# A change to a kernel

A Trainium2 kernel in raw Bass. Each change is traced through the code before it is run; then its result is given, and at the end why.

## The inputs

From the reference program:

~~~python
D_MODEL = 1024
BATCH = 1
SEQ = 512
DEPTH = 2
CHUNK = 64
N_A_LAYERS = DEPTH // 2
N_B_LAYERS = DEPTH - N_A_LAYERS
A_HEADS = 8
A_KEY_DIM = 128
A_VAL_DIM = D_MODEL // A_HEADS
A_FORGET_DIM = A_HEADS * A_KEY_DIM
A_IN_DIM = 2 * A_FORGET_DIM + 2 * D_MODEL
B_HEADS = 16
B_HEAD_DIM = D_MODEL // B_HEADS
B_DIM = B_HEADS * B_HEAD_DIM
B_PAST_CHUNKS = 8
B_BAND = (B_PAST_CHUNKS + 1) * CHUNK
REL_CLIP = 256
N_REL = REL_CLIP + CHUNK
FFN_DIM = -(-8 * D_MODEL // (3 * 256)) * 256
NORM_EPS = 1e-6
N_MOD = 6
MASK_VALUE = -1e30
MIN_FORGET = 1e-30
DEPTH_2 = 1
D_INNER = D_MODEL
M_WIDTH = D_INNER // 2
M_HEADS = 4
M_HEAD_DIM = M_WIDTH // M_HEADS
H_WIDTH = D_INNER - M_WIDTH
H_GROUPS = 8
HYENA_ORDER = 2
N_DIR = 2
CHUNK_2 = 128
FILTER_EMB = 33
FILTER_HIDDEN = 64
N_SIN = 3
DECAY_TARGET = 1e-2
FAST_DECAY_PCT = 0.3
SLOW_DECAY_PCT = 1.5
D_FF = 4 * D_MODEL
N_GATE = 2 * N_DIR * M_HEADS
EPS = 1e-6
OFF_MQ = 0
OFF_MK = OFF_MQ + M_WIDTH
OFF_HV = OFF_MK + M_WIDTH
def setup_inputs(seed=0):
    out = dict(first_inputs(seed))
    for name, value in second_inputs(seed + 1).items():
        if name != "x":
            out[name + "_2"] = value
    return out
def setup_inputs(seed=0):
    import zlib
    import numpy as np
    out = dict(_drawn_inputs(seed))
    spreads = {}
    factors = {'norm_mix': 6.774,
     'norm_ffn': 4.657,
     'a_out_norm': 7.838,
     'kv_norm': 8.0,
     'b_rel_bias': 2.927}
    for name, (base, spread) in spreads.items():
        noise = np.random.default_rng([zlib.crc32(name.encode()), seed]).standard_normal(out[name].shape)
        drawn = base * np.exp(spread * noise) if base else spread * noise
        out[name] = __import__('jax').numpy.asarray(drawn.astype(out[name].dtype))
    for name, factor in factors.items():
        out[name] = (out[name] * factor).astype(out[name].dtype)
    return out
~~~

## The kernel

This version passes the check below. Parts that the changes do not touch are left out, as marked.

~~~python
import itertools
import math
from contextlib import ExitStack
import concourse.bass as bass
from concourse import mybir
F32 = mybir.dt.float32
F32R = mybir.dt.float32r
I8 = mybir.dt.int8
ALU = mybir.AluOpType
ACT = mybir.ActivationFunctionType
AX = mybir.AxisListType
P = 128
SEQ = 512
D = 1024
KC = D // P
TB = SEQ // P
# ... lines 17 to 23 left out
M_HEADS = 4
HW = 512
D_FF = 4 * D
FH = 64
FE = 33
# ... lines 29 to 39 left out
VEC = {}
_at = 0
for _n, _w in VEC_ORDER:
    VEC[_n] = (_at, _at + _w)
    _at += _w
NVEC = _at
FFN_CH = FFN // P
MLP_CH = D_FF // P
FFN_G = FFN_CH // 2
MLP_G = MLP_CH // 2
M_DIRECT = 8
# ... lines 51 to 56 stand in the diff
    def w(label, n, mods=0):
        for i in range(n):
            s.append(("W", label, i))
            s.extend([("M",)] * mods)
# ... lines 61 to 69 stand in the diff
    left = [32]
    def ffn(layer):
# ... lines 72 to 103 left out
HEAD_START = [16, 35, 46, 58, 70, 90, 101, 114, 125]
def plan_heads():
    at = {}
    for h in range(A_HEADS):
        first, gap = HEAD_START[h], HEAD_START[h + 1] - HEAD_START[h]
# ... lines 109 to 135 left out
MOD_POINTS = [(M_DIRECT, 2), (M_POOLED, 5), (24, 6), (52, 13), (NM, NVMOD)]
# ... lines 137 to 143 left out
def plan_outputs():
    first, ready, frees, used = {}, [], [], {}
    places, before, last = [], [], {}
    count = {"act": 0, "dve": 0}
    events = [0]
    def out(label, n, who, share=1, slots=(), banks=None):
        first.setdefault(label, len(ready))
        for i in range(n):
            if i % share == 0:
                count[who] += 1
            frees.append((who, count[who]))
            places.append(banks[i % len(banks)] if banks else len(places) % 4)
            before.append(last.get(places[-1]))
            last[places[-1]] = len(places) - 1
            events[0] += 1
            ready.append(events[0])
            if slots and (i + 1) % (n // len(slots)) == 0:
                used[W_AT[slots[(i + 1) // (n // len(slots)) - 1]]] = events[0]
    def part(slot):
# ... lines 163 to 171 stand in the diff
    for label, i in A_SLOTS:
        if label == "p0":
# ... lines 174 to 216 left out
FIRST, READY, FREES, USED, PLACE, BEFORE = plan_outputs()
# ... lines 218 to 231 left out
NG = 4
MRING = 6
MLP_SUM = 5
FROM_NORM = {"mix0": 0, "ffn0": 8, "kv": 16, "mix1": 24, "ffn1": 32}
def build(nc, A, stop=None):
    hi_ring, raw_ring = 2, 3
    ctx = ExitStack()
    with ctx:
        def sb(name, shape, dt=F32):
            return ctx.enter_context(nc.sbuf_tensor(name, shape, dt))
        def sem(name):
            return ctx.enter_context(nc.semaphore(name))
# ... lines 244 to 249 left out
        g_hi = sb("g_hi", [P, NG, SEQ], F32R)
        g_lo = sb("g_lo", [P, NG, SEQ], F32R)
        H = sb("H", [P, KC, SEQ])
        vec = sb("vec", [P, NVEC])
# ... lines 254 to 267 left out
        scr = sb("scr", [P, 8, SEQ])
# ... lines 269 to 277 left out
        class Arena:
            def __init__(self, at=0):
                self.at = at
            def __call__(self, words):
                a = self.at
                self.at += words
                assert self.at <= pool_words, self.at
                return pool[:, a:a + words]
        def view(ap, *dims):
# ... lines 287 to 294 stand in the diff
        f_a = view(ar(4 * SEQ), 4, SEQ)
# ... lines 296 to 307 stand in the diff
        a_v = view(ar(TB * D), TB, D)
        a_y = view(ar(KC * SEQ), KC, SEQ)
        a_gate = view(ar(4 * SEQ), 4, SEQ)
        a_q = view(ar(2 * SEQ), 2, SEQ)
        a_k = view(ar(2 * SEQ), 2, SEQ)
# ... lines 313 to 317 left out
        ar = Arena()
# ... lines 319 to 321 left out
        ar = Arena()
# ... lines 323 to 333 left out
        ar = Arena()
# ... lines 335 to 357 left out
        ar = Arena(M_HEADS * SEQ)
# ... lines 359 to 365 left out
        spec_dram = nc.dram_tensor("spectra", (2, 2, TB, P, HW), F32).ap()
# ... lines 367 to 369 left out
        mod_sum, mod_col, acol_done = sem("mod_sum"), sem("mod_col"), sem("acol_done")
        product = sem("product")
        free = {"act": sem("out_free_act"), "dve": sem("out_free_dve")}
        gfree = {"act": sem("gram_free_act"), "dve": sem("gram_free_dve")}
        gram_ready = sem("gram_ready")
        vec_in, filt_in, x_in, mask_in, rel_in0, rel_in1, m_in = (
            sem(x) for x in ("vec_in", "filt_in", "x_in", "mask_in", "rel_in0", "rel_in1", "m_in"))
        rel_in = [rel_in0, rel_in1]
        rel_ready, mask_ready, taps_in = sem("rel_ready"), sem("mask_ready"), sem("taps_in")
        w4_in, row_done, row_out = sem("w4_in"), sem("row_done"), sem("row_out")
        const_ready = sem("const_ready")
        cact_ready, lb_d, lb_e, lb_ready = sem("cact_ready"), sem("lb_d"), sem("lb_e"), sem("lb_ready")
        h_upd, sq_done, sq_add = sem("h_upd"), sem("sq_done"), sem("sq_add")
        n_col, n_root, n_diag, n_bc = (sem(x) for x in ("n_col", "n_root", "n_diag", "n_bc"))
        u_t, u_h, u_l = sem("u_t"), sem("u_h"), sem("u_l")
# ... lines 385 to 392 stand in the diff
            sem(x) for x in ("at_s", "at_sc", "at_mx", "at_e", "at_p", "at_tr", "at_pt", "at_v"))
        cv_y, cv_q, tr_done, tr_ev = (sem(x) for x in ("cv_y", "cv_q", "tr_done", "tr_ev"))
        ml_sum = sem("ml_sum")
        mg_q, mg_e, mg_l, mg_rows, mg_tr, mg_cc, mg_em = (
            sem(x) for x in ("mg_q", "mg_e", "mg_l", "mg_rows", "mg_tr", "mg_cc", "mg_em"))
        ml_mb, ml_a, ml_w, ml_m, ml_s, ml_p, ml_num, ml_nev, ml_den, ml_rd, ml_bc, ml_h, ml_sq, ml_bf = (
            sem(x) for x in ("ml_mb", "ml_a", "ml_w", "ml_m", "ml_s", "ml_p", "ml_num", "ml_nev", "ml_den", "ml_rd",
                             "ml_bc", "ml_h", "ml_sq", "ml_bf"))
        ml_g = sem("ml_g")
        ml_col, ml_root, ml_diag, ml_nbc, ml_y = (sem(x) for x in ("ml_col", "ml_root", "ml_diag", "ml_nbc", "ml_y"))
        sp_in = [sem("sp_in0"), sem("sp_in1")]
        hy_y, hy_sq, hy_rs, hy_rt, hy_n, hy_tr, hy_yf = (
            sem(x) for x in ("hy_y", "hy_sq", "hy_rs", "hy_rt", "hy_n", "hy_tr", "hy_yf"))
        out_done = sem("out_done")
        p_col, p_mean, p_sq = (sem(x) for x in ("p_col", "p_mean", "p_sq"))
# ... lines 408 to 410 left out
        def vcol(name, i=0):
            return vec[:, VEC[name][0] + i:VEC[name][0] + i + 1]
# ... lines 413 to 418 left out
        def free_of(n):
            who, value = FREES[n]
            return free[who], value
# ... lines 422 to 431 left out
        def finished(name, c):
            first = {"ffn0": "wo0", "kv": f"fo0_{FFN_G - 1}", "ffn1": "wo1", "final": f"fo1_{FFN_G - 1}", "post2": "wo2",
# ... lines 434 to 445 left out
        def o_ready(pc):
            return (g_l, G_O + pc + 1) if pc < 4 else (u_l, U_O + pc - 3)
        def left_half(ap, m):
            return ap.rearrange("p (n two m) -> p n two m", two=2, m=m)[:, :, 0, :]
        def right_half(ap, m):
            return ap.rearrange("p (n two m) -> p n two m", two=2, m=m)[:, :, 1, :]
# ... lines 452 to 460 stand in the diff
                if s >= raw_ring:
                    kind, n = where[s - raw_ring]
                    if kind == "W":
                        sp.wait_ge(lo_done, n + 1)
                    elif n < M_ROWS:
                        sp.wait_ge(row_done, n + 1)
                    else:
                        sp.wait_ge(*summed(n))
                if item[0] == "W":
                    src = A["wts"][W_SOURCE[w]]
                    where.append(("W", w))
                    w += 1
                else:
                    src = A["wts"][M_SOURCE + m]
# ... lines 475 to 482 left out
        def _(pl):
            links = [0]
            def link(ins):
                ins.then_inc(plink, 1)
                links[0] += 1
                pl.wait_ge(plink, links[0])
            def sum_mods():
                pl.wait_ge(u_l, U_FFN0 + KC)
                for m in range(M_POOLED, NM):
                    s = M_STREAM[m]
                    src = raw[s % raw_ring]
# ... lines 494 to 497 left out
                    link(pl.tensor_tensor(src[:, 0:512], src[:, 0:512], src[:, 512:1024], ALU.add))
                    if m >= MRING:
                        pl.wait_ge(mod_sum, m - MRING + 1)
                    pl.tensor_tensor(macc[:, m % MRING, :], src[:, 0:256], src[:, 256:512], ALU.add).then_inc(m_pooled, 1)
            pl.memset(zcol[:, 0:1], 0.0).then_inc(const_ready, 1)
# ... lines 503 to 514 stand in the diff
            pl.wait_ge(u_l, U_MIX1 + KC)
            for h in range(B_HEADS):
                if h >= 4:
                    pl.wait_ge(at_sc, pair_event(h - 4, TB - 1) + 1)
                pl.dma_start(b_T[:, h % 4, :], A["rel"][h]).then_inc(rel_in[h % 2], 16)
# ... lines 520 to 524 left out
            pl.dma_start(m_tri, A["tri"]).then_inc(m_in, 16)
            pl.dma_start(m_sel[0:M_HEADS, :, :], A["sel"]).then_inc(m_in, 16)
# ... lines 527 to 567 left out
        def _(pe):
            events = [0]
            def three(out, lh, ll, rh, rl, start, stop):
                pe.matmul(out, lh, rh, start=start, stop=False, skip_group_check=True)
                pe.matmul(out, lh, rl, start=False, stop=False, skip_group_check=True)
                return pe.matmul(out, ll, rh, start=False, stop=stop, skip_group_check=True)
            def complete(mm, n=None, slot=None):
                mm.then_inc(product, 1)
                events[0] += 1
                assert n is None or READY[n] == events[0], (n, READY[n], events[0])
                assert slot is None or USED[slot] == events[0], (slot, USED[slot], events[0])
            def claim(n):
                if BEFORE[n] is not None:
                    pe.wait_ge(*free_of(BEFORE[n]))
                return bank[PLACE[n]]
# ... lines 583 to 599 left out
            def row_mod(m):
                s = M_STREAM[m]
                src = raw[s % raw_ring]
                pe.wait_ge(cact_ready, 1)
                pe.wait_ge(raw_in[s % raw_ring], 16 * (s // raw_ring + 1))
                for k in range(KC):
                    mm = pe.matmul(bank[6][0:1, 256 * m:256 * (m + 1)], cact[:, k:k + 1], src[:, k * 256:(k + 1) * 256],
                                   start=(m == 0 and k == 0), stop=(k == KC - 1), skip_group_check=True)
                mm.then_inc(row_done, 1)
# ... lines 609 to 617 left out
            def slot_std(label, i, first, count, nout=2, hook=None):
                w, hi, lo = weights(label, i)
                banks = [claim(first + j) for j in range(nout)]
# ... lines 621 to 631 left out
            def slot_tok(label, i, first, count, hook=None):
                w, hi, lo = weights(label, i)
# ... lines 634 to 648 left out
            def slot_four(label, i, first, hi_src, lo_src, ready, start=True, stop=True):
                w, hi, lo = weights(label, i)
# ... lines 651 to 664 left out
            def slot_out(label, g, first, gcount):
                w, hi, lo = weights(label, g)
# ... lines 667 to 675 left out
            def mlp_slot(g):
                w, hi, lo = weights("mi", g)
                banks = [claim(FIRST[f"mi{g}"] + j) for j in range(2)]
# ... lines 679 to 694 left out
            def norm(name):
                n = NORM[name]
                pe.wait_ge(sq_add, 8 * (MAIN[name] + 1))
                if n:
# ... lines 699 to 705 stand in the diff
                    n = 2 * i + x
# ... lines 707 to 755 stand in the diff
            for j in range(1, 5):
                sin_block(0, j, u_low, lambda k: (u_l, k + 1))
            mod_columns(2)
            mod_columns(3)
            cos_part(1, u_high, lambda k: (u_l, 4 + k + 1), W_AT[("spec", 0)])
# ... lines 761 to 857 left out
            def query_steps(i):
                w, hi, lo = weights("qq", i)
                banks = [claim(FIRST["qq"] + 2 * i + j) for j in range(2)]
# ... lines 861 to 869 left out
            def out_steps(i):
                w, hi, lo = weights("wo1", i)
                banks = [claim(FIRST["wo1"] + 2 * i + j) for j in range(2)]
# ... lines 873 to 965 left out
            for what in range(2):
                for d in range(2):
                    for j in range(TB):
                        c = (what * 8 + d * TB + j) * M_HEADS
                        rows = (gs if what == 0 else gt)[0:M_HEADS, d, j * P:(j + 1) * P]
# ... lines 971 to 973 left out
            def bound(h, d):
                b = 4 + 2 * h + d if h < 2 else 0
                pe.matmul(bank[b][:, :], m_sel[0:M_HEADS, h, :], gi[0:M_HEADS, d, :], start=True, stop=True).then_inc(ml_mb, 1)
# ... lines 977 to 992 left out
            def gate_steps():
                for h in range(M_HEADS):
                    w, hi, lo = weights("mo", h // 2)
# ... lines 996 to 1014 left out
                        fill(1)
# ... lines 1016 to 1030 stand in the diff
                        o = m_off[d][i]
                        mm = pe.matmul(bank[4 + d][:, a:z], m_v[:, i, h * P:(h + 1) * P], m_w[:, 2 * (h % 2) + d, o:o + z - a],
                                       start=(i == order[0]), stop=(i == order[-1]), skip_group_check=True)
                    mm.then_inc(ml_num, 1)
                if h + 2 < M_HEADS:
                    if h:
                        pe.wait_ge(ml_a, 2 * (h + 2))
# ... lines 1038 to 1042 left out
                else:
                    pe.wait_ge(ml_a, 4)
# ... lines 1045 to 1081 left out
            for o in (0, 1):
                for table, f in FORWARD:
                    if table == "a":
                        w, hi, lo = None, hi_c, lo_c
                    else:
                        w, hi, lo = weights("dft", 2 * o + 1)
# ... lines 1088 to 1097 left out
                first = FIRST[f"iy{o}"]
# ... lines 1099 to 1112 left out
                w, hi, lo = weights("dft", 2 * o + 2)
# ... lines 1114 to 1124 left out
            def out_slot(i):
                w, hi, lo = weights("wo2", i)
                banks = [claim(FIRST["wo2"] + 2 * i + j) for j in range(2)]
# ... lines 1128 to 1192 left out
        def _(act):
            fed = [0]
            def feed(upto):
                while fed[0] <= min(upto, NW - 1):
                    w = fed[0]
                    s = W_STREAM[w]
                    act.wait_ge(raw_in[s % raw_ring], 16 * (s // raw_ring + 1))
                    if PREV[w] is not None:
                        act.wait_ge(product, USED[PREV[w]])
                    act.activation(w_hi[RING[w]][:, :], raw[s % raw_ring][:, :], ACT.Copy).then_inc(hi_done, 1)
                    fed[0] += 1
            def ahead(label, i):
                feed(W_AT[(label, i)] + hi_ring - 1)
            def read(n):
                act.wait_ge(product, READY[n])
                return bank[PLACE[n]]
# ... lines 1209 to 1216 left out
            def root(n):
                act.wait_ge(n_col, n + 1)
                scale = 1.0 / P if 1 <= n <= A_HEADS else 1.0 / D
                act.activation(rt[:, 0:TB], bank[6][:, 0:TB], ACT.Sqrt, bias=zcol[:, 1:2], scale=scale).then_inc(n_root, 1)
            def upper_u(name, count, shift, reuse, between=None):
                fp = FROM_NORM[name]
                for c in range(KC):
                    act.wait_ge(u_t, fp + c + 1)
                    act.wait_ge(product, reuse(c))
                    act.activation(u_hi[:, c, :], tn[c % 4], ACT.Identity, bias=shift(c)).then_inc(u_h, 1)
                    if between and c % 2:
                        between(c // 2)
            def modulated(name, count, scale, shift, reuse, between=None):
                act.wait_ge(mod_col, shift + 1)
                upper_u(name, count, lambda c: mcol(shift, c), reuse, between)
            act.wait_ge(vec_in, 16)
            act.wait_ge(const_ready, 4)
# ... lines 1234 to 1246 stand in the diff
                dst = g_hi[:, t, :] if o == 0 else u_hi[:, 4 + t, :]
                act.activation(dst, tap_sum[t], ACT.Copy).then_inc(g_h if o == 0 else u_h, 1)
            def upper_dif(o, t):
                act.wait_ge(*free_of(FIRST[f"taps{o}"] + 2 * t + 1) if t else (tap_done, 2 * o + 2))
                dst = u_hi[:, t, :] if o == 0 else g_hi[:, t, :]
                act.activation(dst, tap_dif[t], ACT.Copy).then_inc(u_h if o == 0 else g_h, 1)
            half = 0
            def spectrum(o, f):
# ... lines 1255 to 1263 stand in the diff
                else:
                    act.activation(st, b[:, :], ACT.Copy, scale=2.0 / (2 * SEQ)).then_inc(spec_ev, 1)
                    half += 1
                    act.wait_ge(spec_ev, half)
# ... lines 1268 to 1306 stand in the diff
                        root(1 + h)
                    if kind == "out":
# ... lines 1309 to 1453 left out
            def middle_tap(n, c, count):
                act.wait_ge(*free_of(n))
                act.activation(cv[:, count % 2, :], cx[:, count % 2, :], ACT.Identity, bias=vcol("conv_b", c),
                               scale=vcol("conv_w", 20 + c)).then_inc(cv_y, 1)
# ... lines 1458 to 1460 left out
            for i in range(4):
                ahead("mqk", i)
                for c in (2 * i, 2 * i + 1):
                    if c >= 2:
                        act.wait_ge(cv_q, c - 1)
                    middle_tap(FIRST["mqk"] + c, c, c)
                for c in (2 * i, 2 * i + 1):
                    query_key(c)
                if i == 0:
# ... lines 1470 to 1475 stand in the diff
                    act.activation(gt[0:M_HEADS], gt[0:M_HEADS], ACT.Ln, bias=onec[0:M_HEADS, 0:1]).then_inc(mg_l, 1)
            def weights_of(h, d):
                act.wait_ge(ml_a, 2 * h + d + 1)
# ... lines 1479 to 1609 left out
        def _(dve):
            links = [0]
            def link(ins):
                ins.then_inc(vlink, 1)
                links[0] += 1
                dve.wait_ge(vlink, links[0])
            fed = [0]
            def take_mods(point):
                sums, vectors = MOD_POINTS[point]
                dve.wait_ge(mod_sum, sums)
                for e in range(MOD_POINTS[point - 1][1] if point else 0, vectors):
# ... lines 1621 to 1623 left out
                    if e in SCALES:
                        idx, gain = SCALES[e]
                        dve.wait_ge(mod_col, e + 1)
                        dve.scalar_tensor_tensor(acol[:, idx * KC:(idx + 1) * KC], modc[:, e * KC:(e + 1) * KC], 1.0, vcols(gain),
                                                 ALU.add, ALU.mult).then_inc(acol_done, 1)
                dve.wait_ge(mod_col, vectors)
            def feed(upto):
                while fed[0] <= min(upto, NW - 1):
                    w = fed[0]
                    dve.wait_ge(hi_done, w + 1)
                    dve.tensor_tensor(w_lo[RING[w]][:, :], raw[W_STREAM[w] % raw_ring][:, :], w_hi[RING[w]][:, :].bitcast(F32),
                                      ALU.subtract).then_inc(lo_done, 1)
                    fed[0] += 1
            def ahead(label, i):
                feed(W_AT[(label, i)] + hi_ring - 1)
            def read(n):
                dve.wait_ge(product, READY[n])
                return bank[PLACE[n]]
# ... lines 1642 to 1650 stand in the diff
                if c == 0:
                    if name == "mlp_pre2":
                        dve.wait_ge(n_col, NORM["post2"] + 1)
                    elif name == "mlp_post2":
                        dve.wait_ge(p_col, 1)
                    elif NORM[name]:
                        dve.wait_ge(n_col, NORM[name])
                    dve.tensor_copy(ssum, sq[0]).then_inc(sq_add, 1)
                else:
                    dve.wait_ge(sq_add, 8 * k + c)
                    dve.tensor_tensor(ssum, ssum, sq[c % 2], ALU.add).then_inc(sq_add, 1)
            def sums(name):
                for c in range(KC):
                    add_square(name, c)
# ... lines 1665 to 1673 left out
            def normalised(name, n, count, gain, shift=None):
# ... lines 1675 to 1677 left out
                def lower(c):
                    dve.wait_ge(u_h, count + c + 1)
                    hi = u_hi[:, c, :].bitcast(F32)
# ... lines 1681 to 1697 left out
            def residual(first, c, gate, before):
# ... lines 1699 to 1701 left out
                dve.scalar_tensor_tensor(H[:, c, :], b[:, :], mcol(gate, c), H[:, c, :], ALU.mult, ALU.add).then_inc(free["dve"], 1)
            def sum_mod(m, k):
                s = M_STREAM[m]
                src, acc = raw[s % raw_ring], macc[:, m % MRING, :]
                if k == 0:
# ... lines 1707 to 1710 left out
                    dve.tensor_scalar(acc, src[:, 0:256], cact[:, 0:1], None, ALU.mult).then_inc(m_step, 1)
                else:
                    dve.wait_ge(m_step, (KC - 1) * M_STEPPED.index(m) + k)
# ... lines 1714 to 1719 stand in the diff
            link(dve.reciprocal(lbt[:, 2, :], lbt[:, 1, :]))
            link(dve.tensor_tensor(lbt[:, 3, :], lbt[:, 1, :], lbt[:, 2, :], ALU.mult))
            link(dve.tensor_tensor(lbt[:, 4, :], lbt[:, 3, :], lbt[:, 3, :], ALU.subtract))
            link(dve.tensor_scalar(lbt[:, 5, :], lbt[:, 4, :], -1.0, 1.0, ALU.mult, ALU.add))
            link(dve.tensor_scalar(lbt[:, 6, :], lbt[:, 5, :], -1.0, None, ALU.mult))
# ... lines 1725 to 1734 stand in the diff
                    link(dve.tensor_scalar(k, k, -ROUND, None, ALU.add))
# ... lines 1736 to 1788 stand in the diff
                    sum_mod(m, x)
            dve.wait_ge(mod_sum, M_ROWS)
            factors(0)
            for m in range(M_DIRECT - 2, M_DIRECT):
                for x in range(KC):
                    sum_mod(m, x)
# ... lines 1795 to 1802 stand in the diff
                lb, oml, noml = (lbt[:, x, h:h + 1] for x in (4, 5, 6))
                f, k = a_tot[:, h % 2, :], a_k[:, h % 2, :]
                dve.wait_ge(*free_of(FIRST[f"zf{h}"]))
                link(dve.tensor_scalar(f, zf, oml, lb, ALU.mult, ALU.add))
# ... lines 1807 to 1809 left out
                dve.tensor_scalar(k, zf, 1.0, noml, ALU.subtract, ALU.mult).then_inc(a_keys, 1)
# ... lines 1811 to 2016 left out
            def outer_taps(n, c, count):
# ... lines 2018 to 2022 left out
                dve.scalar_tensor_tensor(y[:, 0:SEQ - 1], x[:, 1:SEQ], vec[:, w + 40 + c:w + 40 + c + 1], y[:, 0:SEQ - 1],
                                         ALU.mult, ALU.add).then_inc(cv_d, 1)
# ... lines 2025 to 2027 left out
            rows = [x[0:M_HEADS] for x in (gi, gf, gt, gs)]
# ... lines 2029 to 2031 left out
            for i in range(4):
                ahead("mqk", i)
                if i:
                    for c in (2 * i, 2 * i + 1):
                        scaled_conv(FIRST["mqk"] + c, c)
                for c in (2 * i, 2 * i + 1):
                    outer_taps(FIRST["mqk"] + c, c, c)
# ... lines 2039 to 2044 stand in the diff
                        link(dve.tensor_copy(gf[0:M_HEADS, d, :], g_all[64 * d + 32:64 * d + 32 + M_HEADS, :]))
                    dve.scalar_tensor_tensor(r_t, r_f, -1.0, r_f, ALU.mult, ALU.max).then_inc(mg_q, 1)
                if i == 2:
                    dve.wait_ge(mg_l, 1)
                    link(dve.scalar_tensor_tensor(r_f, r_f, 0.0, r_t, ALU.min, ALU.subtract))
# ... lines 2050 to 2052 left out
                if i == 3:
# ... lines 2054 to 2057 left out
                    dve.tensor_tensor(r_t, r_t, r_i, ALU.add).then_inc(mg_rows, 1)
# ... lines 2059 to 2089 left out
            ahead("mo", 0)
            dve.wait_ge(mg_cc, 2)
            for h in range(M_HEADS):
# ... lines 2093 to 2098 stand in the diff
                link(dve.reciprocal(m_rd[:, 0:8], m_dd[:, 0:8]))
                for d in range(2):
# ... lines 2101 to 2105 left out
                dve.tensor_tensor(m_h[:, h, :], scr[:, 2, :], bank[6][:, :], ALU.mult)
                link(dve.tensor_tensor(scr[:, 3, :], scr[:, 3, :], bank[7][:, :], ALU.mult))
# ... lines 2108 to 2115 stand in the diff
            for h in range(M_HEADS):
                dve.wait_ge(og_done, h + 1)
                dve.tensor_tensor(m_h[:, h, :], m_h[:, h, :], m_og[:, h, :], ALU.mult).then_inc(ml_g, 1)
            for i in range(6):
# ... lines 2120 to 2137 left out
                if i == 3:
                    for k in range(4):
                        lower_g(G_Z[0] + k, h_tok[0][:, k, :])
            for o in (0, 1):
                def lower_product(f, o=o):
                    lower_u(U_Y[o] + 2 * f, f, h_t[:, 2 + 2 * (f % 2), :])
                    lower_u(U_Y[o] + 2 * f + 1, 4 + f, h_t[:, 3 + 2 * (f % 2), :])
# ... lines 2145 to 2150 stand in the diff
                    dve.wait_ge(sp_in[f % 2], 32 * (e // 2 + 1))
                    dve.wait_ge(*free_of(FIRST[f"fa{o}_{f}"]))
                    b = read(FIRST[f"fb{o}_{f}"])
# ... lines 2154 to 2160 left out
                    dve.wait_ge(*free_of(FIRST[f"fb{o}_{f}"]))
                    dve.tensor_tensor(yc, aa, bb, ALU.subtract)
                    ins = dve.tensor_tensor(ys, ab, ba, ALU.add)
                    if f == 0:
                        link(ins)
                        dve.tensor_copy(yc[0:1, :], aa[0:1, :])
# ... lines 2167 to 2173 stand in the diff
                    for h in range(M_HEADS):
                        lower_g(G_M + h, m_h[:, h, :])
                for j in range(TB):
                    x = h_tok[o + 1][:, j, :]
                    dve.tensor_tensor(x, read(FIRST[f"iy{o}"] + j)[:, :], x, ALU.mult).then_inc(free["dve"], 1)
# ... lines 2179 to 2270 left out
W_SOURCE, PACKED = [], []
# ... lines 2272 to 2276 left out
M_SOURCE = len(PACKED)
def pack(inputs):
# ... lines 2279 to 2327 left out
    def rows(w, g):
        return by_rows(w[256 * g:256 * (g + 1)], 2)
    def slot(label, i):
# ... lines 2331 to 2349 left out
        src = {"wo0": f["a_w_out"][0], "kk": kv[:, :D], "qq": f["b_w_q"][0], "wo1": f["b_w_o"][0], "mqk": w2, "mo": w2[:, 3072:],
# ... lines 2351 to 2387 left out
def kernel(**inputs):
# ... lines 2389 to 2392 left out
    arrays, A = {}, {}
    for name, a in pack(inputs).items():
        a = np.ascontiguousarray(a)
        arrays[f"in_{name}"] = a
        A[name] = nc.dram_tensor(f"in_{name}", a.shape, mybir.dt.from_np(a.dtype), kind="ExternalInput").ap()
    A["out"] = nc.dram_tensor("out", (D, SEQ), F32, kind="ExternalOutput").ap()
# ... lines 2399 to 2401 left out
~~~

## The check

Each version is built for the chip and then run in the instruction-level simulator with its race detector on. The run must end, and the outputs must be finite and agree with the reference within bounds. A version can fail by a data race, a semaphore race, a deadlock, NaN or inf, wrong values, a read of memory that it has not written, or a refusal by the build. The simulator fills memory that was never written with NaN and refuses most reads of bytes that still belong to an earlier tile.

## Change 1, to the kernel above

~~~diff
--- before.py
+++ after.py
@@ -51,6 +51,7 @@
 M_HOOKED = 12
 M_POOLED = M_DIRECT + M_HOOKED
 M_ROWS = 2
+TAP_ORDER = (1, 2, 3, 0)
 M_STEPPED = list(range(M_ROWS, M_POOLED))
 def plan_stream():
     s = []
@@ -61,9 +62,8 @@
     def one(label, i, mods=0):
         s.append(("W", label, i))
         s.extend([("M",)] * mods)
-    s.extend([("M",)] * M_ROWS)
-    one("spec", 0, 1)
-    one("spec", 1, M_DIRECT - M_ROWS - 1)
+    one("spec", 0, M_ROWS)
+    one("spec", 1, M_DIRECT - M_ROWS)
     for idx, (label, i) in enumerate(A_SLOTS):
         one(label, i, 1 if 1 <= idx <= M_HOOKED else 0)
     w("wo0", 4)
@@ -163,9 +163,9 @@
         events[0] += 1
         used[W_AT[slot]] = events[0]
     out("filt", 6, "dve")
-    out("taps0", 2 * TB, "dve", banks=(4, 5))
+    out("taps0", 2 * TB, "dve", banks=(0, 1, 2, 3))
+    out("taps1", 2 * TB, "dve", banks=(4, 5))
     out("cosp0", 4, "act", banks=(0, 1, 2, 3))
-    out("taps1", 2 * TB, "dve", banks=(4, 5))
     out("sinp0", 5, "act", banks=(0, 1, 2, 3))
     out("cosp1", 4, "act", slots=[("spec", 0)], banks=(0, 1, 2, 3))
     out("sinp1", 5, "act", slots=[("spec", 1)], banks=(0, 1, 2, 3))
@@ -287,8 +287,8 @@
             letters = "abcd"[:len(dims)]
             return ap.rearrange(f"p ({' '.join(letters)}) -> p {' '.join(letters)}", **dict(zip(letters, dims)))
         ar = Arena()
-        f_w1 = ar(FH)
-        f_w2 = view(ar(2 * FH), 2, FH)
+        f_w1 = view(ar(2 * FH), 2, FH)
+        f_w2 = view(ar(4 * FH), 2, 2, FH)
         f_w4 = ar(4 * HW)
         f_z = ar(SEQ)
         f_h = view(ar(3 * SEQ), 3, SEQ)
@@ -296,12 +296,11 @@
         f_bias = ar(2 * HW)
         win = view(ar(TB * HW), TB, HW)
         tap = view(ar(4 * HW), 4, HW)
-        spec_st = view(ar(2 * HW), 2, HW)
+        spec_st = view(ar(4 * HW), 4, HW)
         spec_ny = ar(HW)
-        f_wd = ar(2 * HW)
         tap_sum = [tap[:, t, :] for t in range(TB)]
         tap_dif = [scr[:, 2 + t, :] for t in range(TB)]
-        f_row = scr[0:1, 1, :]
+        f_row = f_z[0:1, :]
         m_row = scr[0:1, 7, :]
         masks = ar(NLEV * P)
         ar = Arena()
@@ -385,8 +384,9 @@
         g_h, g_l = sem("g_h"), sem("g_l")
         vlink, plink = sem("vlink"), sem("plink")
         f_red, f_sin, tap_done, f_ws = sem("f_red"), sem("f_sin"), sem("tap_done"), sem("f_ws")
+        f_dup = sem("f_dup")
         spec_ev = sem("spec_ev")
-        spec_out = [sem("spec_out0"), sem("spec_out1")]
+        spec_out = [sem(f"spec_out{x}") for x in range(4)]
         a_keys, a_qf, a_lvl, a_os, a_yd, a_gated = (sem(x) for x in ("a_keys", "a_qf", "a_lvl", "a_os", "a_yd", "a_gated"))
         sg_done = sem("sg_done")
         at_s, at_sc, at_mx, at_e, at_p, at_tr, at_pt, at_v = (
@@ -452,9 +452,11 @@
         @block.sync
         def _(sp):
             sp.dma_start(vec[:, :], A["vec"]).then_inc(vec_in, 16)
-            sp.dma_start(f_w1[0:FE, :], A["filt_w1"]).then_inc(filt_in, 16)
+            for x in range(2):
+                sp.dma_start(f_w1[0:FE, x, :], A["filt_w1"]).then_inc(filt_in, 16)
             sp.dma_start(f_z[0:FE, :], A["filt_z"]).then_inc(filt_in, 16)
-            sp.dma_start(f_w2[0:FH, :, :], A["filt_w23"]).then_inc(filt_in, 16)
+            for x in range(2):
+                sp.dma_start(f_w2[0:FH, :, x, :], A["filt_w23"]).then_inc(filt_in, 16)
             where = []
             w = m = 0
             for s, item in enumerate(STREAM):
@@ -503,12 +505,35 @@
             pl.memset(zcol[:, 1:2], EPS).then_inc(const_ready, 1)
             pl.memset(onec[:, :], 1.0).then_inc(const_ready, 1)
             pl.memset(ones[:, :], 1.0).then_inc(const_ready, 1)
-            pl.wait_ge(filt_in, 16 * 3)
-            pl.dma_start(f_w4[0:FH, :], A["filt_w4"]).then_inc(w4_in, 16)
+            pl.wait_ge(filt_in, 16 * 5)
+            for x in range(2):
+                pl.dma_start(f_w4[x * FH:(x + 1) * FH, :], A["filt_w4"]).then_inc(w4_in, 16)
             pl.dma_start(win, A["window"]).then_inc(taps_in, 16)
             pl.dma_start(f_bias[0:1, :], A["filt_bias"]).then_inc(taps_in, 16)
             pl.dma_start(ident[:, :], A["ident"]).then_inc(taps_in, 16)
             pl.dma_start(masks, A["masks"]).then_inc(mask_in, 16)
+            pl.wait_ge(const_ready, 4)
+            pl.wait_ge(w4_in, 32)
+            for x, op in ((0, ALU.add), (1, ALU.subtract)):
+                rows = slice(x * FH, (x + 1) * FH)
+                if x:
+                    pl.wait_ge(f_ws, x)
+                pl.tensor_tensor(f_w4[rows, 0:2 * HW], f_w4[rows, 0:2 * HW], f_w4[rows, 2 * HW:4 * HW], op).then_inc(f_ws, 1)
+            pl.wait_ge(taps_in, 16 * 3)
+            pl.wait_ge(f_ws, 2)
+            for o in (0, 1):
+                first = FIRST[f"taps{o}"]
+                if o:
+                    pl.wait_ge(tap_done, 2)
+                a, b = tap_sum[0][0:1, :], tap_dif[0][0:1, :]
+                bias = f_bias[0:1, o * HW:(o + 1) * HW]
+                pl.wait_ge(*free_of(first + 1))
+                link(pl.tensor_tensor(f_row, a, b, ALU.add))
+                link(pl.tensor_scalar(f_row, f_row, 0.5, None, ALU.mult))
+                pl.tensor_tensor(a, f_row, bias, ALU.add).then_inc(tap_done, 1)
+                pl.wait_ge(tap_done, 2 * o + 1)
+                pl.tensor_tensor(b, f_row, bias, ALU.add).then_inc(tap_done, 1)
+            pl.wait_ge(tap_done, 4)
             pl.wait_ge(mask_in, 16)
             pl.tensor_copy(a_mask, masks.rearrange("p (l t) -> p l t", l=NLEV)).then_inc(mask_ready, 1)
             sum_mods()
@@ -699,7 +724,7 @@
                     pe.wait_ge(*released(n - 1))
                 norm_cols(n, ssum)
                 norm_bc(n)
-            pe.wait_ge(filt_in, 16 * 3)
+            pe.wait_ge(filt_in, 16 * 5)
             pe.wait_ge(const_ready, 4)
             for i in range(3):
                 for x in range(2):
@@ -707,49 +732,53 @@
                     b = claim(n)
                     c = x * SEQ // 2
                     if i == 0:
-                        mm = pe.matmul(b[0:FH, 0:SEQ // 2], f_w1[0:FE, :], f_z[0:FE, c:c + SEQ // 2], start=True, stop=True)
+                        mm = pe.matmul(b[:, 0:SEQ // 2], f_w1[0:FE, :, :], f_z[0:FE, c:c + SEQ // 2], start=True, stop=True)
                     else:
                         pe.wait_ge(f_sin, n - 1)
-                        mm = pe.matmul(b[0:FH, 0:SEQ // 2], f_w2[0:FH, i - 1, :], f_h[0:FH, i - 1, c:c + SEQ // 2], start=True, stop=True)
+                        mm = pe.matmul(b[:, 0:SEQ // 2], f_w2[0:FH, i - 1, :, :], f_h[0:FH, i - 1, c:c + SEQ // 2], start=True, stop=True)
                     complete(mm, n)
-                if i:
-                    row_mod(i - 1)
-            def taps(o):
-                for t in range(TB):
-                    for x, w4 in ((0, f_w4), (1, f_wd)):
-                        n = FIRST[f"taps{o}"] + 2 * t + x
-                        b = claim(n)
-                        complete(pe.matmul(b[:, :], f_h[0:FH, 2, t * P:(t + 1) * P], w4[0:FH, o * HW:(o + 1) * HW],
-                                           start=True, stop=True), n)
-            def cos_part(o, src, ready, slot=None):
+            def taps(o, t):
+                n = FIRST[f"taps{o}"] + 2 * t
+                banks = [claim(n), claim(n + 1)]
+                for x in range(2):
+                    rows = slice(x * FH, (x + 1) * FH)
+                    complete(pe.matmul(banks[x][:, :], f_h[rows, 2, t * P:(t + 1) * P], f_w4[rows, o * HW:(o + 1) * HW],
+                                       start=True, stop=True), n + x)
+            def cos_part(o, src, ready, slot=None, between=None):
                 _, hi, lo = weights("spec", 0)
                 first = FIRST[f"cosp{o}"]
                 banks = [claim(first + j) for j in range(4)]
                 sh, sl = src
-                for k in range(4):
-                    pe.wait_ge(*ready(k))
+                for x, k in enumerate(TAP_ORDER):
+                    pe.wait_ge(*ready(x))
                     for j in range(4):
                         c = k * 512 + j * P
-                        mm = three(banks[j][:, :], hi[:, c:c + P], lo[:, c:c + P], sh[:, k, :], sl[:, k, :], k == 0, k == 3)
-                        if k == 3:
+                        mm = three(banks[j][:, :], hi[:, c:c + P], lo[:, c:c + P], sh[:, k, :], sl[:, k, :], x == 0, x == 3)
+                        if x == 3:
                             complete(mm, first + j, slot if j == 3 else None)
+                    if between:
+                        between(x)
             def sin_block(o, j, src, ready, slot=None):
                 _, hi, lo = weights("spec", 1)
                 n = FIRST[f"sinp{o}"] + j
                 b = claim(n)
                 sh, sl = src
-                for k in range(4):
-                    pe.wait_ge(*ready(k))
+                for x, k in enumerate(TAP_ORDER):
+                    pe.wait_ge(*ready(x))
                     c = k * 512 + max(j - 1, 0) * P
-                    mm = three(b[:, :], hi[:, c:c + P], lo[:, c:c + P], sh[:, k, :], sl[:, k, :], k == 0, k == 3)
+                    mm = three(b[:, :], hi[:, c:c + P], lo[:, c:c + P], sh[:, k, :], sl[:, k, :], x == 0, x == 3)
                 complete(mm, n, slot)
             g_all4, u_low, u_high = (g_hi, g_lo), (u_hi[:, 0:4, :], u_lo[:, 0:4, :]), (u_hi[:, 4:8, :], u_lo[:, 4:8, :])
             pe.wait_ge(f_sin, 6)
             pe.wait_ge(f_ws, 2)
-            taps(0)
+            pe.wait_ge(taps_in, 16 * 3)
+            for t in range(TB):
+                taps(0, t)
+            row_mod(0)
+            taps(1, 0)
+            row_mod(1)
+            cos_part(0, g_all4, lambda k: (g_l, k + 1), between=lambda x: x < TB - 1 and taps(1, x + 1))
             row_columns()
-            cos_part(0, g_all4, lambda k: (g_l, k + 1))
-            taps(1)
             sin_block(0, 0, g_all4, lambda k: (g_l, k + 1))
             pe.wait_ge(sq_add, 8)
             norm_cols(0, ssum)
@@ -1016,15 +1045,15 @@
             head_scores(0)
             fill(2)
             for h in range(M_HEADS):
+                if 2 <= h + 1 < M_HEADS:
+                    pe.wait_ge(ml_a, 2 * (h + 1) + 1)
+                    bound(h + 1, 1)
                 pe.wait_ge(ml_p, 8 * (h + 1))
                 if h:
                     pe.wait_ge(ml_nev, 2 * h)
                 else:
                     pe.wait_ge(ml_a, 2)
                 for d in range(2):
-                    if d and 2 <= h + 1 < M_HEADS:
-                        pe.wait_ge(ml_a, 2 * (h + 1) + 1)
-                        bound(h + 1, 1)
                     order = range(TB) if d == 0 else range(TB - 1, -1, -1)
                     for i in order:
                         a, z = (i * P, SEQ) if d == 0 else (0, (i + 1) * P)
@@ -1234,13 +1263,13 @@
             act.activation(cact[:, :], vcols("c"), ACT.Silu).then_inc(cact_ready, 1)
             act.wait_ge(lb_d, 1)
             act.activation(lbt[:, 1, :], lbt[:, 0, :], ACT.Exp).then_inc(lb_e, 1)
-            act.wait_ge(filt_in, 16 * 3)
+            act.wait_ge(filt_in, 16 * 5)
             act.dma_start(H[:, :, :], A["x"].rearrange("(c p) t -> p c t", p=P)).then_inc(x_in, 16)
             for i in range(3):
                 for x in range(2):
                     c = x * SEQ // 2
                     act.wait_ge(f_red, 2 * i + x + 1)
-                    act.activation(f_h[0:FH, i, c:c + SEQ // 2], f_a[0:FH, 3, c:c + SEQ // 2], ACT.Sin).then_inc(f_sin, 1)
+                    act.activation(f_h[:, i, c:c + SEQ // 2], f_a[:, 3, c:c + SEQ // 2], ACT.Sin).then_inc(f_sin, 1)
             feed(0)
             def upper_sum(o, t):
                 act.wait_ge(*free_of(FIRST[f"taps{o}"] + 2 * t) if t else (tap_done, 2 * o + 1))
@@ -1255,9 +1284,9 @@
                 nonlocal half
                 n = FIRST[f"cosp{o}"] + f if f < TB else FIRST[f"sinp{o}"] + 1 + f - TB
                 e = 8 * o + f
-                if e >= 2:
-                    act.wait_ge(spec_out[e % 2], 16 * (e // 2))
-                st = spec_st[:, e % 2, :]
+                if e >= 4:
+                    act.wait_ge(spec_out[e % 4], 16 * (e // 4))
+                st = spec_st[:, e % 4, :]
                 b = read(n)
                 if f % TB:
                     act.activation(st, b[:, :], ACT.Copy, scale=2.0 / (2 * SEQ)).then_inc(free["act"], 1)
@@ -1268,39 +1297,39 @@
                     src, scale = (b[0:1, :], 1.0 / (2 * SEQ)) if f == 0 else (spec_ny[0:1, :], 1.0)
                     act.activation(st[0:1, :], src, ACT.Copy, scale=scale).then_inc(free["act"], 1)
                 act.wait_ge(free["act"], FREES[n][1])
-                act.dma_start(spec_dram[o, f // TB, f % TB], st).then_inc(spec_out[e % 2], 16)
+                act.dma_start(spec_dram[o, f // TB, f % TB], st).then_inc(spec_out[e % 4], 16)
             def nyquist(o):
                 n = FIRST[f"sinp{o}"]
                 act.activation(spec_ny[0:1, :], read(n)[0:1, :], ACT.Copy, scale=1.0 / (2 * SEQ)).then_inc(free["act"], 1)
                 act.wait_ge(free["act"], FREES[n][1])
-            for t in range(TB):
+            for t in TAP_ORDER:
                 upper_sum(0, t)
-                if t:
-                    upper_dif(0, t - 1)
-            upper_dif(0, TB - 1)
+            for t in TAP_ORDER:
+                upper_dif(0, t)
+            feed(1)
             act.wait_ge(row_done, M_ROWS)
             act.activation(m_row, bank[6][0:1, :], ACT.Copy).then_inc(row_out, 1)
-            feed(1)
             squares("mix0", H)
+            for t in TAP_ORDER:
+                upper_sum(1, t)
             for f in range(TB):
                 spectrum(0, f)
-            for t in range(TB):
-                upper_sum(1, t)
             nyquist(0)
             act.wait_ge(product, READY[FIRST["sinp0"]])
-            for t in range(TB):
+            for t in TAP_ORDER:
                 upper_dif(1, t)
             root(0)
             for f in range(TB, 2 * TB):
                 spectrum(0, f)
             for f in range(TB):
                 spectrum(1, f)
-            feed(2)
+                if f == 1:
+                    feed(2)
             nyquist(1)
             modulated("mix0", U_MIX0, SC1_0, SH1_0, lambda c: READY[FIRST["sinp0"] + 4] if c < 4 else READY[FIRST["sinp1"]],
                       lambda x: spectrum(1, TB + x))
-            act.wait_ge(spec_out[0], 16 * 8)
-            act.wait_ge(spec_out[1], 16 * 8)
+            for x in range(4):
+                act.wait_ge(spec_out[x], 16 * 4)
             def do(events):
                 for kind, h, step in events:
                     if kind == "columns":
@@ -1470,6 +1499,7 @@
                     act.wait_ge(*free_of(FIRST["mgate"]))
                     act.activation(g_all, g_all, ACT.Identity, bias=vcol("b_gates")).then_inc(mg_b, 1)
                 if i == 1:
+                    ahead("mqk", 2)
                     act.wait_ge(mg_q, 1)
                     act.activation(gt[0:M_HEADS], gt[0:M_HEADS], ACT.Exp, scale=-1.0).then_inc(mg_e, 1)
                     act.wait_ge(mg_e, 1)
@@ -1642,9 +1672,10 @@
             def lower_u(n, k, src):
                 dve.wait_ge(u_h, n + 1)
                 dve.tensor_tensor(u_lo[:, k, :], src, u_hi[:, k, :].bitcast(F32), ALU.subtract).then_inc(u_l, 1)
-            def lower_g(n, src):
+            def lower_g(n, src, at=None):
+                at = n % NG if at is None else at
                 dve.wait_ge(g_h, n + 1)
-                dve.tensor_tensor(g_lo[:, n % NG, :], src, g_hi[:, n % NG, :].bitcast(F32), ALU.subtract).then_inc(g_l, 1)
+                dve.tensor_tensor(g_lo[:, at, :], src, g_hi[:, at, :].bitcast(F32), ALU.subtract).then_inc(g_l, 1)
             def add_square(name, c):
                 k = MAIN[name]
                 dve.wait_ge(sq_done, 8 * k + c + 1)
@@ -1714,6 +1745,9 @@
                     ins = dve.scalar_tensor_tensor(acc, src[:, k * 256:(k + 1) * 256], cact[:, k:k + 1], acc, ALU.mult, ALU.add)
                     ins.then_inc(m_hooked if k == KC - 1 else m_step, 1)
             dve.wait_ge(vec_in, 16)
+            for name in ("filt_b", "filt_fr"):
+                a, z = VEC[name]
+                dve.tensor_copy(vec[FH:2 * FH, a:z], vec[0:FH, a:z]).then_inc(f_dup, 1)
             dve.wait_ge(const_ready, 4)
             dve.tensor_tensor(lbt[:, 0, :], vcols("a_lb"), vcols("a_lb"), ALU.subtract).then_inc(lb_d, 1)
             dve.wait_ge(lb_e, 1)
@@ -1725,10 +1759,11 @@
             for i in range(3):
                 for x in range(2):
                     n, c = 2 * i + x, x * SEQ // 2
-                    a, k, r, s = (f_a[0:FH, y, c:c + SEQ // 2] for y in (1, 2, 0, 3))
+                    dve.wait_ge(f_dup, 2)
+                    a, k, r, s = (f_a[:, y, c:c + SEQ // 2] for y in (1, 2, 0, 3))
                     if i:
                         dve.wait_ge(f_sin, n - 1)
-                    dve.tensor_scalar(a, read(n)[0:FH, 0:SEQ // 2], vcol("filt_b", i)[0:FH], vcol("filt_fr", i)[0:FH],
+                    dve.tensor_scalar(a, read(n)[:, 0:SEQ // 2], vcol("filt_b", i), vcol("filt_fr", i),
                                       ALU.add, ALU.mult).then_inc(free["dve"], 1)
                     dve.wait_ge(*free_of(n))
                     link(dve.tensor_scalar(k, a, 1.0 / TWO_PI, ROUND, ALU.mult, ALU.add))
@@ -1736,53 +1771,42 @@
                     link(dve.scalar_tensor_tensor(r, k, -TWO_PI_HI, a, ALU.mult, ALU.add))
                     link(dve.scalar_tensor_tensor(r, k, -(TWO_PI - TWO_PI_HI), r, ALU.mult, ALU.add))
                     dve.tensor_scalar(s, r, 3.1415925, -3.1415925, ALU.min, ALU.max).then_inc(f_red, 1)
-            dve.wait_ge(w4_in, 16)
-            front, rear = f_w4[0:FH, 0:2 * HW], f_w4[0:FH, 2 * HW:4 * HW]
-            dve.tensor_tensor(f_wd[0:FH, :], front, rear, ALU.subtract).then_inc(f_ws, 1)
-            dve.wait_ge(f_ws, 1)
-            dve.tensor_tensor(front, front, rear, ALU.add).then_inc(f_ws, 1)
+            feed(0)
             dve.wait_ge(taps_in, 16 * 3)
             def window(o, t):
                 first = FIRST[f"taps{o}"] + 2 * t
                 if o:
-                    dve.wait_ge(g_l, t + 1)
-                    dve.wait_ge(u_l, t + 1)
+                    dve.wait_ge(g_l, TB)
+                    dve.wait_ge(u_l, TB)
                 for x, dst in ((0, tap_sum[t]), (1, tap_dif[t])):
                     dve.tensor_tensor(dst, read(first + x)[:, :], win[:, t, :], ALU.mult).then_inc(free["dve"], 1)
-                if t:
-                    return
-                dve.wait_ge(*free_of(first + 1))
-                if o:
-                    dve.wait_ge(sq_add, 8)
-                a, b = tap_sum[0][0:1, :], tap_dif[0][0:1, :]
-                link(dve.tensor_tensor(f_row, a, b, ALU.add))
-                bias = f_bias[0:1, o * HW:(o + 1) * HW]
-                dve.scalar_tensor_tensor(a, f_row, 0.5, bias, ALU.mult, ALU.add).then_inc(tap_done, 1)
-                dve.scalar_tensor_tensor(b, f_row, 0.5, bias, ALU.mult, ALU.add).then_inc(tap_done, 1)
             def lower_sum(o, t):
-                (lower_g(t, tap_sum[t]) if o == 0 else lower_u(4 + t, 4 + t, tap_sum[t]))
+                x = TAP_ORDER.index(t) if o == 0 else TB + TAP_ORDER.index(t)
+                (lower_g(x, tap_sum[t], t) if o == 0 else lower_u(x, 4 + t, tap_sum[t]))
             def lower_dif(o, t):
-                (lower_u(t, t, tap_dif[t]) if o == 0 else lower_g(4 + t, tap_dif[t]))
+                x = TAP_ORDER.index(t)
+                (lower_u(x, t, tap_dif[t]) if o == 0 else lower_g(TB + x, tap_dif[t], t))
             for t in range(TB):
                 window(0, t)
-                if t == 1:
-                    feed(0)
-                if t:
-                    lower_sum(0, t - 1)
-            lower_sum(0, TB - 1)
-            for t in range(TB):
+            for t in TAP_ORDER:
+                lower_sum(0, t)
+            for t in TAP_ORDER:
                 lower_dif(0, t)
+            window(1, 0)
             feed(1)
+            window(1, 1)
             dve.wait_ge(x_in, 16)
-            sums("mix0")
+            for c in range(4):
+                add_square("mix0", c)
+            window(1, 2)
+            for c in range(4, KC):
+                add_square("mix0", c)
+            window(1, 3)
+            for t in TAP_ORDER:
+                lower_sum(1, t)
             for x in range(KC):
                 sum_mod(2, x)
-            for t in range(TB):
-                window(1, t)
-                if t:
-                    lower_sum(1, t - 1)
-            lower_sum(1, TB - 1)
-            for t in range(TB):
+            for t in TAP_ORDER:
                 lower_dif(1, t)
             for m in range(3, M_DIRECT - 2):
                 for x in range(KC):
@@ -1795,8 +1819,8 @@
             feed(2)
             take_mods(MODS_MIX0)
             modulated("mix0", 0, U_MIX0, SC1_0, SH1_0)
-            dve.wait_ge(spec_out[0], 16 * 8)
-            dve.wait_ge(spec_out[1], 16 * 8)
+            for x in range(4):
+                dve.wait_ge(spec_out[x], 16 * 4)
             dve.wait_ge(mask_ready, 1)
             link(dve.memset(a_p, 0.0))
             def head_keys(h):
@@ -2039,6 +2063,7 @@
                 for c in (2 * i, 2 * i + 1):
                     update_H(c)
                 if i == 1:
+                    ahead("mqk", 2)
                     dve.wait_ge(mg_b, 1)
                     for d in range(2):
                         dve.tensor_copy(gi[0:M_HEADS, d, :], g_all[64 * d:64 * d + M_HEADS, :])
@@ -2093,6 +2118,8 @@
                 if h + 1 < M_HEADS:
                     masked(h + 1)
                     scaled_out(FIRST["mo"] + h, m_og[:, h, :])
+                if h == 2:
+                    ahead("mo", 1)
                 dve.wait_ge(ml_den, h + 1)
                 link(dve.tensor_tensor(m_dd[:, 0:8], bank[6][:, 0:8], em[:, :, h], ALU.max))
                 link(dve.scalar_tensor_tensor(m_dd[:, 0:8], bank[6][:, 0:8], -1.0, m_dd[:, 0:8], ALU.mult, ALU.max))
@@ -2108,8 +2135,6 @@
                 dve.tensor_tensor(m_h[:, h, :], m_h[:, h, :], scr[:, 3, :], ALU.add).then_inc(ml_h, 1)
                 if h + 2 < M_HEADS:
                     exponents(h + 2, 1)
-                if h == 1:
-                    ahead("mo", 1)
             scaled_out(FIRST["mo"] + M_HEADS - 1, m_og[:, M_HEADS - 1, :])
             ahead("h2", 0)
             dve.wait_ge(ml_h, M_HEADS)
@@ -2145,6 +2170,7 @@
                 for f in range(4):
                     e = 4 * o + f
                     if f == 3:
+                        lower_product(2)
                         ahead("dft", 2 * o + 1)
                     if f >= 2:
                         dve.wait_ge(u_l, U_Y[o] + 2 * (f - 1))
@@ -2167,7 +2193,7 @@
                         ins = dve.tensor_copy(ys[0:1, :], bb[0:1, :])
                     ins.then_inc(hy_y, 1)
                     dve.wait_ge(hy_y, e + 1)
-                    if f:
+                    if f in (1, 2):
                         lower_product(f - 1)
                 lower_product(3)
                 if o:
~~~

### Trace

1. Hunks in order.
- TAP_ORDER = (1,2,3,0) is added. The stream becomes W0, M0, M1, W1, M2 to M7.
- plan_outputs: taps0 moves to banks 0-3. taps1 stays on 4,5 but is planned before cosp0.
- Pool: f_w1 and f_w2 double, spec_st goes from 2 to 4 slots, f_wd goes, and f_row moves to f_z row 0.
- Semaphores: f_dup is new, and spec_out becomes four.
- SP: five filter DMAs, so filt_in reaches 80.
- GpSimd: two f_w4 loads, the sum/difference, and the tap-0 fix.
- PE: 128-row filter outputs, taps(o,t) from partition halves, `between`, and row_mod/row_columns moved. bound(h+1,1) moves up.
- ACT: new tap order, spec_out modulo 4, feed(1)/feed(2) moved, and an early ahead("mqk",2).
- DVE: vec duplication, new window/lower order, ahead("mqk",2) and ahead("mo",1) moved, lower_product(2) earlier.

2. Stream. With raw_ring 3: s0=W0, s1=M0, s2=M1, s3=W1, s4..s9=M2..M7, s10=W2. s3 waits lo_done 1, given by DVE `feed(0)` before the windows. s4 and s5 wait row_done 1 and 2; s6 waits lo_done 2; s10 waits for M5. The mod count is 2+6 = 8, as before. DVE sums M2 to M5 in order before its feed(2), so no slot waits on a later one.

3. Product numbering. filt takes events 1-6, taps0 7-14, taps1 15-22, cosp0 23-26. PE issues taps(0,0..3), then taps(1,0) for 15 and 16. cos_part then runs x=0, taps(1,1), x=1, taps(1,2), x=2, taps(1,3) for 21 and 22, and completes its own blocks only at x==3. Those are 23-26, so the READY assertion holds. row_mod increments row_done, not product. DVE frees run filt 1-6, taps0 7-14, taps1 15-22 in code order.

4. Does `between` deadlock? taps(1,1) claims banks 4,5, so it needs window(1,0). That waits g_l 4 and u_l 4, which DVE issued earlier from taps0 alone, and products 15,16, issued before cos_part. window(1,1) follows `feed(1)`, whose hi comes from ACT feed(1); that needs only s3 and a ring slot without a predecessor. window(1,2) sits after four add_squares. ACT's squares need row_done 2, and PE issued row_mod(1) before cos_part. The cycle does not exist.

5. Banks. filt occupies 0,1,2,3,0,1. taps0 t=0 claims banks 0,1 behind filt 4,5; t=1 claims 2,3; t=2 claims 0,1 behind its own t=0. cosp0 claims behind taps0 t=2,3, freed by DVE. The Trainium skill warns that different row tiles may not write one bank at once. In the taps, rows 0-63 always go to banks 0, 2 or 4 and rows 64-127 to 1, 3 or 5, and reuse waits for an evacuation. Closed by `banks = [claim(n), claim(n + 1)]`.

6. Filter duplicates. f_w1 [33,2,64] gives 128 output partitions, and both halves are loaded by counted DMAs (5 x 16 = 80). The f_w2 copies sit at `[0:FH, :, x, :]`. Biases for partitions 64-127 come from two disjoint DVE copies, and `dve.wait_ge(f_dup, 2)` precedes their use. f_h is then written on all 128 partitions, so f_h[64:128] in taps is initialised. f_w4 is loaded twice under w4_in 32; rows 0-63 become the sum and rows 64-127 the difference, each op within its own partitions. PE waits f_ws 2. Values match the removed f_wd form.

7. Tap 0 on GpSimd. It reads tap_sum[0] and tap_dif[0] after `free_of(first + 1)`. f_row overwrites f_z row 0, whose PE readers finished before f_sin and hence before taps0. Each step is linked; `a` gives tap_done 1, which is waited for, then `b` gives 2. For o=1, tap_done 2 closes the last f_row read. All operands are SBUF, so the PSUM ban on GpSimd is not touched. ACT's upper_sum(o,0) waits 2o+1 and upper_dif(o,0) waits 2o+2. DVE's lower of tap 0 follows through g_h 4 or u_h 4.

8. Counting with TAP_ORDER. Tap 1 is count 1, tap 0 count 4. lower_g(x, tap_sum[t], t) waits g_h x+1 and writes slot t; cos_part waits ready(x) and reads k=TAP_ORDER[x]. For o=1, lower_u(4+x, 4+t) waits u_h 5..8 and lower_g(4+x, ., t) waits g_h 5..8. start at x==0 and stop at x==3 follow the trip, not k.

9. Overwrites. window(1,t) replaces tap_sum[t] and tap_dif[t] after g_l 4 and u_l 4, which imply that ACT's, DVE's and GpSimd's readers ended. ACT upper_dif(1) overwrites g_hi after product READY[sinp0], so cosp0 and sin block 0 are done. The removed sq_add 8 wait guarded f_row in scr[1], and f_row no longer lives there.

10. spec_out: e=4 waits 16 on semaphore 0, e=15 waits 48 on semaphore 3, and the totals are 64 each, as ACT and DVE wait. Other users of spec_out, if any, are not printed. ACT frees stay 4,5,4,5 in the same order. feed(2) inside spectrum(1,1) waits for cosp1 complete; PE reaches that without later ACT frees.

11. Space: +64 +128 +1024 -1024 = +192 words (768 bytes) in this arena. pool_words is left out, so no total can be formed. The mask copy is later, but DVE's `mask_ready` wait remains.

12. row_columns now follows cos_part. Its bank is left out; its input row_out comes from ACT without needing cosp0. sin_block(0,0) still follows, and mod_sum is still delivered before DVE waits for M_ROWS.

13. bound(2,1) now comes before the ml_p wait of h=1, with ml_a 5 kept, so bank 0's earlier bound has been read. Could ml_a 5 need head 1's numerator? Ahead of `exponents(h + 2, 1)`, DVE's h=0 trip prints only head-0 results plus masked(1), whose scores were already needed ahead of the numerator. The exact place of exponents(2,0) is left out; nothing printed makes a cycle.

14. ahead("mqk",2) at i==1: the ring slot's predecessor mqk1 has been read by both engines by then, and ACT feeds before waiting mg_q, so DVE's wait is met. ahead("mo",1) moves later only; PE's mo1 was fed by ahead("mo",0).

15. lower_product(2) at the start of f=3 reads h_t[2,3], written at f=2 and waited by hy_y. The order 0,1,2,3 of u_l is unchanged. f=3 writes h_t[4,5] and waits U_Y+4, that is products 0 and 1. ACT's u_h for product 2 depends on hy_y of f=2, already given.

16. Forecast: no fault appears on the printed lines. The riskiest new access is GpSimd's rewrite of row 0 of the taps beside ACT and DVE, closed by `free_of(first + 1)` and the tap_done waits. What remains open is the unseen pool size and the unseen order around exponents. The version is expected to pass.

Verdict before the run: it passes the check (chance of passing: 77 in 100).

### Result

The version passed the check. It also gave the right result on a Trainium2 chip.

## Why change 1 passed

A near version failed with a data race:

~~~text
RaceCondition: Serialization hazard (Pool instruction with Q7 core 4 writing SBUF partitions 64-79 then Pool instruction with Q7 core 0 writing SBUF partitions 64-79): the earlier instruction is Pool instruction #8 and engine Pool is only synchronized with Pool instructions through #4 when the current instruction issues; two Q7 cores both reading, or both writing, the same 16 SBUF partitions at the same time can corrupt data and hang the Pool engine (seen on trn2 hardware). Make the Pool engine wait for the earlier instruction's completion before it issues the current one.
Earlier instruction:
[cut]
~~~

From that version to this one:

~~~diff
--- before.py
+++ after.py
@@ -513,11 +513,17 @@
             pl.dma_start(ident[:, :], A["ident"]).then_inc(taps_in, 16)
             pl.dma_start(masks, A["masks"]).then_inc(mask_in, 16)
+            pl.wait_ge(const_ready, 4)
             pl.wait_ge(w4_in, 32)
             for x, op in ((0, ALU.add), (1, ALU.subtract)):
                 rows = slice(x * FH, (x + 1) * FH)
+                if x:
+                    pl.wait_ge(f_ws, x)
                 pl.tensor_tensor(f_w4[rows, 0:2 * HW], f_w4[rows, 0:2 * HW], f_w4[rows, 2 * HW:4 * HW], op).then_inc(f_ws, 1)
             pl.wait_ge(taps_in, 16 * 3)
+            pl.wait_ge(f_ws, 2)
             for o in (0, 1):
                 first = FIRST[f"taps{o}"]
+                if o:
+                    pl.wait_ge(tap_done, 2)
                 a, b = tap_sum[0][0:1, :], tap_dif[0][0:1, :]
                 bias = f_bias[0:1, o * HW:(o + 1) * HW]
@@ -526,5 +532,7 @@
                 link(pl.tensor_scalar(f_row, f_row, 0.5, None, ALU.mult))
                 pl.tensor_tensor(a, f_row, bias, ALU.add).then_inc(tap_done, 1)
+                pl.wait_ge(tap_done, 2 * o + 1)
                 pl.tensor_tensor(b, f_row, bias, ALU.add).then_inc(tap_done, 1)
+            pl.wait_ge(tap_done, 4)
             pl.wait_ge(mask_in, 16)
             pl.tensor_copy(a_mask, masks.rearrange("p (l t) -> p l t", l=NLEV)).then_inc(mask_ready, 1)
~~~

The most breakable place is the move of the f_w4 sum and difference to `pl.tensor_tensor`. The settled rule, which the message applies, counts Q7 cores from the operand's start partition. A 128-partition `pl.memset` therefore writes partitions 64-79 with core 4. The x=1 operation starts at partition 64 (`rows = slice(x * FH, (x + 1) * FH)`, FH = 64), so core 0 writes 64-79.

The near version's message gives exactly this pair of cores. Its earlier instruction is likely one of the four constant memsets: the x=0 operation spans partitions 0-63, cores 0-3, and has no core 4. Waits on DMA semaphores do not cover those memsets.

`pl.wait_ge(const_ready, 4)` closes the pair, since each of the four memsets increments `const_ready`.

The mirror case is x=1 followed by `pl.tensor_copy(a_mask, ...)`, likely on 128 partitions. `pl.wait_ge(f_ws, 2)` orders x=1 first; the near version lacks that wait, but its message reports the other pair, and `pl.wait_ge(*free_of(first + 1))` already follows PE's own `pe.wait_ge(f_ws, 2)`. The x=0/x=1 pair shares no partitions, and the row-0 fixes stay on core 0. The kernel before change 1 did the sum and difference on DVE, so those printed lines made no such pair.

The trace in hindsight. The forecast was right, but the trace never tested the risk that broke the near version. Step 6 checks f_w4 only with "each op within its own partitions", which is true but leaves out which Q7 core writes them. Step 7 examines GpSimd only at row 0, and step 16 names that row as riskiest; the sharper risk was partitions 64-79, closed by the `const_ready` wait. Recounted: events 23-26 for cosp0, 48 at e=15, 64 per `spec_out` semaphore and +192 words hold. Steps 9, 10, 11, 12 and 13 rest partly on left-out lines. The pass settles, for this build and run, the pool size of step 11 and the order around exponents of step 13.

To carry over. When work moves to Pool with an operand starting at partition 64, map each Q7 core from that start and check that every other Pool instruction starting at partition 0 in which a different Q7 core also reads, or also writes, the same 16 partitions is separated from it by a completion wait or an explicit drain, also where it is not a neighbouring instruction.
